# A change to a kernel

A Trainium2 kernel in raw Bass. Each change is traced through the code before it is run; then its result is given, and at the end why.

## The inputs

From the reference program:

~~~python
D_MODEL = 1024
BATCH = 1
SEQ = 512
DEPTH = 2
N_MIXERS = 2
N_RET_LAYERS = (DEPTH + 1) // 2
N_DSA_LAYERS = DEPTH // 2
D_FF = 2816
RMS_EPS = 1e-6
RET_HEADS = 4
RET_DK = D_MODEL // RET_HEADS
RET_DV = 2 * RET_DK
RET_CHUNK = 128
ROT_BASE = 10000.0
RET_IN = 2 * RET_HEADS * RET_DK + 2 * RET_HEADS * RET_DV
DSA_HEADS = 8
DSA_HEAD_DIM = D_MODEL // DSA_HEADS
DSA_Q_RANK = 256
DSA_KV_RANK = 256
IDX_HEADS = 8
IDX_DIM = 64
TOPK_MAX = 256
Q_BLOCK = 128
DSA_IN = DSA_Q_RANK + DSA_KV_RANK + IDX_DIM + IDX_HEADS
kernel_name = 'hybrid_retention_dsa_macaron'
_drawn_inputs = setup_inputs
def setup_inputs(seed: int = 0) -> dict:
    key = jax.random.key(seed)
    ks = iter(jax.random.split(key, 32))
    def w(shape, fan_in):
        return jax.random.normal(next(ks), shape, jnp.float32) * (fan_in ** -0.5)
    def gain(shape):
        return 1.0 + 0.02 * jax.random.normal(next(ks), shape, jnp.float32)
    NR, ND = N_RET_LAYERS, N_DSA_LAYERS
    return {
        'x': jax.random.normal(next(ks), (BATCH, SEQ, D_MODEL), jnp.float32),
        'norm_ffn1': gain((DEPTH, D_MODEL)),
        'w_ffn1_in': w((DEPTH, D_MODEL, 2 * D_FF), D_MODEL),
        'w_ffn1_out': w((DEPTH, D_FF, D_MODEL), D_FF),
        'norm_mix': gain((DEPTH, D_MODEL)),
        'norm_ffn2': gain((DEPTH, D_MODEL)),
        'w_ffn2_in': w((DEPTH, D_MODEL, 2 * D_FF), D_MODEL),
        'w_ffn2_out': w((DEPTH, D_FF, D_MODEL), D_FF),
        'ret_w_in': w((NR, D_MODEL, RET_IN), D_MODEL),
        'ret_w_out': w((NR, RET_HEADS * RET_DV, D_MODEL), RET_HEADS * RET_DV),
        'dsa_w_in': w((ND, D_MODEL, DSA_IN), D_MODEL),
        'dsa_q_norm': gain((ND, DSA_Q_RANK)),
        'dsa_kv_norm': gain((ND, DSA_KV_RANK)),
        'dsa_w_uq': w((ND, DSA_Q_RANK, DSA_HEADS * DSA_HEAD_DIM), DSA_Q_RANK),
        'dsa_w_qidx': w((ND, DSA_Q_RANK, IDX_HEADS * IDX_DIM), DSA_Q_RANK),
        'dsa_kidx_g': gain((ND, IDX_DIM)),
        'dsa_kidx_b': 0.02 * jax.random.normal(next(ks), (ND, IDX_DIM), jnp.float32),
        'dsa_w_uk': w((ND, DSA_KV_RANK, DSA_HEADS, DSA_HEAD_DIM), DSA_KV_RANK),
        'dsa_w_uv': w((ND, DSA_KV_RANK, DSA_HEADS, DSA_HEAD_DIM), DSA_KV_RANK),
        'dsa_w_out': w((ND, DSA_HEADS * DSA_HEAD_DIM, D_MODEL), DSA_HEADS * DSA_HEAD_DIM),
        'final_norm': gain((D_MODEL,)),
    }
def setup_inputs(seed=0):
    import zlib
    import numpy as np
    out = dict(_drawn_inputs(seed))
    spreads = {}
    factors = {'norm_ffn1': 3.043,
     'norm_ffn2': 4.071,
     'dsa_q_norm': 5.059,
     'dsa_kv_norm': 8.0,
     'dsa_kidx_g': 5.427,
     'dsa_kidx_b': 5.04,
     'final_norm': 2.95}
    for name, (base, spread) in spreads.items():
        noise = np.random.default_rng([zlib.crc32(name.encode()), seed]).standard_normal(out[name].shape)
        drawn = base * np.exp(spread * noise) if base else spread * noise
        out[name] = __import__('jax').numpy.asarray(drawn.astype(out[name].dtype))
    for name, factor in factors.items():
        out[name] = (out[name] * factor).astype(out[name].dtype)
    return out
~~~

## The kernel

This version passes the check below. Parts that the changes do not touch are left out, as marked.

~~~python
from contextlib import ExitStack
import numpy as np
import concourse.bass as bass
from concourse import mybir
P = 128
D_MODEL, SEQ, D_FF = 1024, 512, 2816
EPS = 1e-6
CHUNKS = D_MODEL // P
BLOCKS = SEQ // P
FF_TILES = D_FF // P
RET_HEADS, RET_DK, RET_DV = 4, 256, 512
ROT_BASE = 10000.0
# ... lines 13 to 22 left out
HALF_TILES = FF_TILES // 2
OUT_UNIT = HALF_TILES * P
FFN_OUT_UNITS = 2 * CHUNKS
# ... lines 26 to 33 left out
SUBLAYERS = ("ffn", "ret", "ffn", "ffn", "dsa", "ffn")
N_PRODUCTS = 7
OUT_TILES = CHUNKS // 2
OUT_STEPS = N_PRODUCTS * OUT_TILES
UNITS_OF = {"ffn": OUT_STEPS, "ret": 0, "dsa": DSA_UNITS}
FIRST_UNIT = [sum(UNITS_OF[k] for k in SUBLAYERS[:s]) for s in range(len(SUBLAYERS) + 1)]
STATS = [("norm", _s) for _s in range(len(SUBLAYERS) + 1)]
HALF_CHUNKS, HALF_SEQ = CHUNKS // 2, SEQ // 2
GROUP_TILES = 4
GROUPS = FF_TILES // GROUP_TILES
# ... lines 44 to 50 left out
TURNED = 2 + 4 * GROUPS
OUT_PRODUCTS = ("x11w11", "x12w21", "S1T1", "S2T2", "S3T3", "x22T4", "S4w22")
OUT_QUARTERS = {"x11w11": "w11", "x12w21": "w21", "S4w22": "w22"}
T_SUMS = ("S1T1", "S2T2", "S3T3", "x22T4")
T_TERMS = {"S1T1": ("w11", "w12"), "S2T2": ("S1T1", "w22"), "S3T3": ("w12", "w22"), "x22T4": ("S2T2", "w21")}
# ... lines 56 to 110 left out
def build(nc, ctx, x_in, w_ffn_in, w_ffn_out, w_ret_in, w_ret_out, w_dsa, w_dsa_idx,
          gains_in, rotary_in, decay_in, out):
    LINE = 128
    base = (nc.sbuf_base + 63) // 64 * 64
    def at(name, offset, width, dtype=FP32):
        return nc.alloc_sbuf_tensor_at(name, [P, width], dtype, offset=offset)
    def row(name, offset, widths, dtype=FP32):
        tensors = []
        for n, width in enumerate(widths):
# ... lines 120 to 132 left out
    x_at = (small_end + LINE - 1) // LINE * LINE
    chunk = 4 * SEQ
    x_res = at("x_res", x_at, CHUNKS * SEQ)
    xn_hi = at("xn_hi", x_at + CHUNKS * chunk, CHUNKS * SEQ, FP32R)
    xn_lo = at("xn_lo", x_at + 2 * CHUNKS * chunk, CHUNKS * SEQ, FP32R)
    sums_at = x_at + 3 * CHUNKS * chunk
    SUM = HALF_CHUNKS * HALF_SEQ
    s_raw = [at(f"s_raw{n}", sums_at + 8 * SUM * n + 4 * SUM, SUM) for n in range(4)]
    s_lo = [at(f"s_lo{n}", sums_at + 8 * SUM * n + 4 * SUM, SUM, FP32R) for n in range(4)]
# ... lines 142 to 148 stand in the diff
    part_hi = [at(f"part_hi{n}", part_at[n], PART, FP32R) for n in range(4)]
    part_lo = [at(f"part_lo{n}", part_at[n] + 4 * PART, PART, FP32R) for n in range(4)]
    post = room + 8 * 8192
    p1, u2, v, p5 = [[at(f"{name}_{t}", post + 4096 * n + chunk * t, SEQ) for t in range(2)]
                      for n, name in enumerate(("p1", "u2", "v", "p5"))]
    rest_gated = at("rest_gated", post + 4096, BLOCKS * 2 * P)
    square_sum = at("square_sum", post + 16384, SEQ)
    identity = at("identity", post + 16384 + chunk, P)
    ones = at("ones", post + 16384 + chunk + 4 * P, P)
    rest_at = {0: post, 2: sums_at + 16384, 3: sums_at + 16384, 5: room}
    rest_raw = {s: at(f"rest_raw{s}", a, 2 * UNIT) for s, a in rest_at.items()}
    out_size = 4 * OUT_UNIT
    place_size = 2 * out_size
# ... lines 162 to 170 stand in the diff
    assert left_size == place_size and left_lo_at[1] + left_size <= sums_at + 1024
    out_raw = {n: at(f"out_raw_{n}", a, OUT_UNIT) for n, a in place_at.items()}
    out_lo = {n: at(f"out_lo_{n}", a, OUT_UNIT, FP32R) for n, a in place_at.items()}
    out_hi = {n: at(f"out_hi_{n}", a + out_size, OUT_UNIT, FP32R) for n, a in place_at.items()}
    first_raw = [at(f"first_raw{n}", sums_at + 1024 + out_size * n, OUT_UNIT) for n in range(OUT_TILES)]
# ... lines 176 to 181 stand in the diff
    w_lo = row("w_lo", gated_at, [UNIT] * 2, FP32R)
    dsa_out_parts = [(at(f"dsa_out_hi{n}", x_at + (1 + n) * CHUNKS * chunk, UNIT, FP32R),
                      at(f"dsa_out_lo{n}", x_at + (1 + n) * CHUNKS * chunk + 4 * UNIT, UNIT, FP32R))
                     for n in range(2)]
    first_temp = at("first_temp", gated_at, CHUNKS * SEQ)
    sum_part = at("sum_part", gated_at + 12 * chunk, HALF_CHUNKS * HALF_SEQ)
    last_diagonal = at("last_diagonal", sums_at + HALF_CHUNKS * chunk, SEQ)
# ... lines 189 to 192 left out
    top = gated_at
    def place(name, width, dtype=FP32):
        nonlocal top
        t = at(name, top, width, dtype)
        top += (4 * width + 31) // 32 * 32
# ... lines 198 to 254 left out
    k_idx_hi, k_idx_lo = ([nc.alloc_sbuf_tensor_at(f"{name}{n}", [P, SEQ], FP32R, offset=k_at[i + n])
                           for n in range(2)] for name, i in (("k_idx_hi", 0), ("k_idx_lo", 2)))
    idx_copy = place("idx_copy", SEQ)
    dsa_square = place("dsa_square", SEQ)
    dsa_diagonal = place("dsa_diagonal", SEQ)
    assert top <= post + 16384
    squares_at = {"ffn": at("ffn_square", post + 3 * chunk, SEQ),
# ... lines 262 to 268 stand in the diff
    gains_loaded, rotary_loaded = sem("gains_loaded"), sem("rotary_loaded")
    x_squared = sem("x_squared")
    decay_loaded = sem("decay_loaded")
    raw_loaded = [sem(f"raw_loaded{n}") for n in range(2)] + [sem("uq_loaded")]
    w_hi_made, w_lo_made = sem("w_hi_made"), sem("w_lo_made")
    unit_done = sem("unit_done")
    half_done = sem("half_done")
    x_updated = sem("x_updated")
# ... lines 277 to 285 left out
    x_added = sem("x_added")
# ... lines 287 to 325 left out
    out_loaded = {place: sem(f"out_loaded_{place}") for place in sorted(set(OUT_PLACES))}
# ... lines 327 to 336 left out
    v_made, up1_made, up2_made = sem("v_made"), sem("up1_made"), sem("up2_made")
    gate1_summed, gate1_made, gate2_summed, gate2_made = (
        sem("gate1_summed"), sem("gate1_made"), sem("gate2_summed"), sem("gate2_made"))
    gated1_made, gated2_made = sem("gated1_made"), sem("gated2_made")
    gated_turned, gated_stored = sem("gated_turned"), sem("gated_stored")
# ... lines 342 to 374 left out
    def cols(t, i, width=SEQ):
        return t[:, bass.ts(i, width)]
    def tile(t, i):
        return t[:, i * P:(i + 1) * P]
# ... lines 379 to 402 left out
    def quarter_pair(f, quarter, dt):
        half, columns = {"w11": (0, 0), "w12": (0, 1), "w21": (1, 0), "w22": (1, 1)}[quarter]
        first = f * FFN_OUT_UNITS + 2 * (OUT_TILES * columns + dt)
        return w_ffn_out[first:first + 4].rearrange("(d h) p c -> p d h c", h=2)[:, :, half]
    def t_pair(f, name, dt):
        first = (f * len(T_SUMS) + T_SUMS.index(name)) * OUT_TILES + dt
# ... lines 409 to 422 left out
    def left_tiles(t, p, j):
        a, b = LEFT_BATCHES[p][j]
        return t[:, :].rearrange("p (n t) -> p n t", n=HALF_TILES)[:, a:b]
    def gated_tiles(t, half, tokens, a=0, b=HALF_TILES):
        tiles = t[:, :].rearrange("p (n t) -> p n t", n=FF_TILES)
        return tiles[:, HALF_TILES * half + a:HALF_TILES * half + b, HALF_SEQ * tokens:HALF_SEQ * (tokens + 1)]
    def left_raw(p, j):
        name = OUT_PRODUCTS[p]
        if name in ("S1T1", "S2T2"):
            return left_tiles(left_sum, p, j)
        half, tokens = {"x11w11": (0, 0), "x12w21": (1, 0), "S3T3": (0, 0), "x22T4": (1, 1), "S4w22": (1, 0)}[name]
        return gated_tiles(gated_raw, half, tokens, *LEFT_BATCHES[p][j])
    def left_low_of(p, j):
        name = OUT_PRODUCTS[p]
        if name in ("x11w11", "x12w21", "S1T1", "S2T2"):
# ... lines 438 to 460 stand in the diff
        return len(X_ADDS) * ffn_of(s) + x_adds(s).index(name) + 1
    def ffn_of(s):
        return SUBLAYERS[:s].count("ffn")
    def unit_loads(u):
        s = stage_of(u)
        n = u - FIRST_UNIT[s]
        before = sum(UNITS_OF[k] for k in SUBLAYERS[:s] if k != "ffn")
# ... lines 468 to 471 left out
    def w_space_free(engine, u):
        s = stage_of(u)
        n = u - FIRST_UNIT[s]
        if SUBLAYERS[s] != "ffn" and n < 2:
            engine.wait_ge(unit_done, FIRST_UNIT[s] - 2 * OUT_TILES)
# ... lines 477 to 554 left out
    def _(sp):
# ... lines 556 to 559 left out
        def load_first(u, source):
            sp.wait_ge(unit_done, FIRST_UNIT[stage_of(u)] - 2 * OUT_TILES)
# ... lines 562 to 570 left out
        def load_quad(s, g, n):
            f = ffn_of(s)
            at = {"w11": 0, "w21": 1, "w12": 2, "w22": 3}[QUADS[n]] * HALF_CHUNKS * P
            first = f * FF_TILES + GROUP_TILES * g
            source = w_ffn_in[first:first + GROUP_TILES].rearrange("u p c -> p u c")
            sp.dma_start(in_four(quad[n]), source[:, :, at:at + HALF_CHUNKS * P]).then_inc(quad_loaded[n], 16)
        for s, kind in enumerate(SUBLAYERS):
            u0, g0 = FIRST_UNIT[s], groups_before(s)
            if kind == "ffn":
# ... lines 580 to 583 left out
                elif SUBLAYERS[s - 1] == "ffn":
                    sp.wait_ge(unit_done, u0 - 2 * OUT_TILES)
                elif SUBLAYERS[s - 1] == "ret":
                    sp.wait_ge(ret_part_used, ret_product(RET_HEADS - 1, "S4w22"))
# ... lines 588 to 603 left out
                for g in range(GROUPS):
                    if g > 0:
                        sp.wait_ge(sums_made, 8 * (g0 + g))
                    load_quad(s, g, 0)
                    if g > 0:
                        sp.wait_ge(part_lo_made, parts + part_of(g - 1, PRODUCTS.index("S3T3"), 1) + 1)
                    load_quad(s, g, 1)
                    if g > 0:
                        sp.wait_ge(part_lo_made, parts + part_of(g - 1, PRODUCTS.index("S4w22"), 1) + 1)
                    load_quad(s, g, 2)
                    if g > 0:
                        sp.wait_ge(part_lo_made, parts + part_of(g - 1, PRODUCTS.index("x22T4"), 1) + 1)
# ... lines 616 to 618 left out
                for i in range(OUT_TILES):
                    last_in = "S2T2" if i < 2 else "S3T3"
                    sp.wait_ge(part_used, parts_through(f, GROUPS - 1, PRODUCTS.index(last_in)))
                    load_out_unit(i)
                for i in range(OUT_TILES, OUT_STEPS):
                    name, dt, before = out_name(i), i % OUT_TILES, out_before(i)
                    if OUT_PLACES[i] == "J":
                        sp.wait_ge(unit_done, u0 + out_count("S2T2") + OUT_TILES)
                    elif OUT_PLACES[i] == "F" and before is None:
                        sp.wait_ge(unit_done, u0 + out_count("S1T1") + OUT_TILES)
                    elif OUT_PLACES[i] in "GH" and before is None:
                        sp.wait_ge(w_lo_made, u0 + (2 if OUT_PLACES[i] == "G" else 4))
                    elif before is None:
                        sp.wait_ge(part_used, parts_through(f, GROUPS - 1, PRODUCTS.index("x22T4")))
# ... lines 633 to 637 left out
            elif kind == "ret":
                sp.wait_ge(unit_done, u0 - 2 * OUT_TILES)
# ... lines 640 to 726 left out
    def _(pool):
# ... lines 728 to 734 left out
        def sum_norm_squares(s, chunk_ready, square):
            before = squares_before(("norm", s))
            nc.gpsimd.memset(square_sum[:, :], 0.0).then_inc(squares_done, 1)
            def chunk(k):
# ... lines 739 to 751 left out
        for s, kind in enumerate(SUBLAYERS):
# ... lines 753 to 825 left out
            if kind == "ffn":
                f = ffn_of(s)
                def t_copy(name, dt):
                    first = T_TERMS[name][0]
# ... lines 830 to 837 left out
                def quads_in(g):
                    pool.wait_ge(quad_loaded[3], 16 * (GROUPS * f + g + 1))
# ... lines 840 to 862 left out
            sum_norm_squares(s + 1, lambda k: pool.wait_ge(x_updated, k + (CHUNKS * s + 1)), squares_at[kind])
        inverse_rms(("norm", len(SUBLAYERS)), r_col)
    @block.scalar
    def _(act):
        copy = ACT.Copy
        def split_unit(u, pair=0):
# ... lines 869 to 878 left out
            nc.scalar.activation(hi[:, :size], raw[:, :size], copy).then_inc(w_hi_made, 1)
        def split_part(f, h, source, ready=None):
# ... lines 881 to 884 left out
            nc.scalar.activation(in_four(part_hi[part_slot(h)]), source, copy).then_inc(part_hi_made, 1)
# ... lines 886 to 892 left out
        def split_ret(kind, h, i):
            n = ret_part(kind, h, i)
            source, of = ret_source(kind, h, i)
            if 2 <= n < 6:
                act.wait_ge(unit_done, FIRST_UNIT[SUBLAYERS.index("ret")] - (1 if n < 4 else 0))
# ... lines 898 to 901 left out
            elif kind == "g" and "T" in PRODUCTS[i // 2]:
                before = 2 * ("S1T1", "S2T2", "S3T3", "x22T4").index(PRODUCTS[i // 2])
                act.wait_ge(sums_made, 8 * (g0 + h) + before + i % 2 + 1)
            else:
                act.wait_ge(ret_quad_loaded[of], ret_load_count(of, (kind, h)))
            nc.scalar.activation(ret_part_bufs(kind, h, i)[0], source, copy).then_inc(ret_hi_made, 1)
# ... lines 908 to 910 left out
        def copy_broadcast(which, to):
            act.wait_ge(broadcast_done, broadcast_count(which))
            nc.scalar.activation(to[:, :], bank[STAT_BANK][:, :], copy).then_inc(r_ready, 1)
        def residual(s, d):
            act.wait_ge(x_updated, CHUNKS * s + 1 + d)
            stream_hi(s + 1, d)
        def scaled_copy(s, k):
            nc.scalar.activation(cols(ret_sum_part, k, HALF_SEQ), cols(x_res, HALF_CHUNKS + k)[:, HALF_SEQ:],
                                 copy, scale=gain(s, HALF_CHUNKS + k)).then_inc(x22_scaled, 1)
# ... lines 920 to 932 left out
        for s, kind in enumerate(SUBLAYERS):
            u0 = FIRST_UNIT[s]
            g0, m = groups_before(s), sums_before(s)
            last = s == len(SUBLAYERS) - 1
            if kind == "ffn":
# ... lines 938 to 943 left out
                for k in range(HALF_CHUNKS):
                    nc.scalar.activation(cols(sum_part, k, HALF_SEQ), cols(x_res, HALF_CHUNKS + k)[:, HALF_SEQ:],
                                         copy, scale=gain(s, HALF_CHUNKS + k)).then_inc(x22_scaled, 1)
# ... lines 947 to 953 left out
                def sum_hi(n):
                    nc.scalar.activation(s_hi[n][:, :], s_raw[n][:, :], copy).then_inc(s_hi_made, 1)
                def group_part(g, i, half):
                    n = {"x11w11": 0, "S1T1": 0, "S2T2": 0, "x12w21": 3, "S3T3": 1, "S4w22": 2, "x22T4": 3}
                    name = PRODUCTS[i]
                    if "T" in name:
                        before = 2 * ("S1T1", "S2T2", "S3T3", "x22T4").index(name)
                        ready = sums_made, sums0 + 8 * g + before + half + 1
                    else:
                        ready = quad_loaded[n[name]], 16 * (GROUPS * f + g + 1)
# ... lines 964 to 967 left out
                def copy_product(g, i, to, copied):
                    act.wait_ge(part_used, parts_through(f, g, i))
                    for t in range(2):
                        nc.scalar.activation(to[t][:, :], bank[(0, 4)[i] + t][:, :], copy).then_inc(copied, 1)
                def store_turned(g, half):
                    for n in range(2):
                        act.wait_ge(gated_turned, turned0 + 2 + 4 * g + 2 * half + n + 1)
# ... lines 975 to 981 stand in the diff
                        act.wait_ge(gated_turned, turned0 + n + 1)
                        nc.scalar.activation(cols(gated_raw, REST[n]), bank[6 + n][:, :], copy)\
                            .then_inc(gated_stored, 1)
                def rest_gate():
                    act.wait_ge(part_used, parts_through(f, 0, -1))
                    act.wait_ge(r_col_done, stat_count(("norm", s)))
                    for t in range(BLOCKS):
                        both = bank[(6, 7, 2, 3)[t]][:, :].rearrange("p (n a c) -> p n a c", n=2, a=2)
                        nc.scalar.activation(rest_of(t), both[:, :, 0, :], ACT.Silu, scale=r_col[:, t:t + 1])\
                            .then_inc(rest_gate_made, 1)
                def gate_1(g):
                    act.wait_ge(part_used, parts_through(f, g, PRODUCTS.index("x12w21")))
                    for t in range(2):
                        act.wait_ge(u2_made, 2 * (g0 + g) + t + 1)
                        nc.scalar.activation(p1[t][:, :], bank[t][:, :], ACT.Silu, scale=r_col[:, t:t + 1])\
                            .then_inc(gate1_made, 1)
                def gate_2(g):
                    for t in range(2):
                        act.wait_ge(gate2_summed, 2 * (g0 + g) + t + 1)
                        nc.scalar.activation(u2[t][:, :], u2[t][:, :], ACT.Silu, scale=r_col[:, 2 + t:3 + t])\
                            .then_inc(gate2_made, 1)
                def out_high(i):
                    if OUT_PLACES[i] == "A" and out_before(i) is None:
                        act.wait_ge(part_used, parts_through(f, GROUPS - 1, PRODUCTS.index("S4w22")))
                    elif OUT_PLACES[i] == "I":
                        act.wait_ge(part_used, parts_through(f, GROUPS - 1, PRODUCTS.index("S4w22")))
                        act.wait_ge(part_lo_made, parts_through(f, GROUPS - 1, PRODUCTS.index("x22T4")))
                    elif i < OUT_TILES:
                        act.wait_ge(part_used, parts_through(f, GROUPS - 1, PRODUCTS.index("x22T4")))
                        act.wait_ge(gated1_made, 2 * GROUPS * (f + 1))
                    act.wait_ge(out_loaded[OUT_PLACES[i]], loads_count(f, i))
                    raw, hi, _ = out_bufs(i)
                    nc.scalar.activation(hi[:, :], raw[:, :], copy).then_inc(w_hi_made, 1)
                def left_high(p, j):
                    name = OUT_PRODUCTS[p]
                    if name == "x11w11":
                        act.wait_ge(sums_made, sums0 + 8 * GROUPS)
                        act.wait_ge(part_lo_made, parts_through(f, GROUPS - 1, PRODUCTS.index("S3T3")))
                        if j > 0:
                            act.wait_ge(part_lo_made, parts_through(f, GROUPS - 1, PRODUCTS.index("S4w22")))
                        act.wait_ge(gated_stored, turned0 + 2 + 4 * 3)
                    elif name == "x12w21":
                        act.wait_ge(unit_done, u0 + OUT_PLACES.index("I") + 1)
                        act.wait_ge(gated_stored, turned0 + TURNED - 2)
                    else:
                        act.wait_ge(unit_done, u0 + out_count(OUT_PRODUCTS[p - 2]) + OUT_TILES)
# ... lines 1028 to 1031 left out
                def square(k):
                    done = squares_before(("norm", s + 1))
                    act.wait_ge(x_updated, CHUNKS * s + 1 + k)
# ... lines 1035 to 1053 left out
                for g in range(GROUPS):
# ... lines 1055 to 1068 left out
                    if g > 0:
                        act.wait_ge(gated1_made, 2 * (GROUPS * f + g))
# ... lines 1071 to 1159 left out
            elif kind == "ret":
                def sum_hi(n, made):
                    act.wait_ge(s_made, 13 * m + made)
                    raw = ret_s2 if n == 1 else s_raw[n]
                    nc.scalar.activation(s_hi[n][:, :], raw[:, :], copy).then_inc(s_hi_made, 1)
# ... lines 1165 to 1382 left out
    def _(dve):
# ... lines 1384 to 1388 left out
        def link(instruction):
            dve.wait_ge(vector_step, count_step(instruction))
# ... lines 1391 to 1443 left out
        def first_s2(s, k):
            dve.wait_ge(s_made, 13 * sums_before(s) + k + 1)
            nc.vector.scalar_tensor_tensor(
                cols(ret_s2, k, HALF_SEQ), cols(x_res, k)[:, :HALF_SEQ],
                minus_gains[:, bass.ds(s * CHUNKS + k, 1)],
                cols(s_raw[0], k, HALF_SEQ), ALU.mult, ALU.add).then_inc(s_made, 1)
# ... lines 1450 to 1459 left out
        for s, kind in enumerate(SUBLAYERS):
            u0 = FIRST_UNIT[s]
            g0, m = groups_before(s), sums_before(s)
# ... lines 1463 to 1466 left out
            if kind == "ffn":
# ... lines 1468 to 1479 left out
                def make_s2():
                    for k in range(HALF_CHUNKS):
                        dve.wait_ge(s_made, 13 * m + k + 1)
                        nc.vector.scalar_tensor_tensor(
                            cols(s_raw[1], k, HALF_SEQ), cols(x_res, k)[:, :HALF_SEQ], minus_gain(k),
                            cols(s_raw[0], k, HALF_SEQ), ALU.mult, ALU.add).then_inc(s_made, 1)
# ... lines 1486 to 1513 left out
                def add_quads(g, to, other, after, summed=None, halves=range(2)):
                    dve.wait_ge(quad_loaded[to], 16 * (GROUPS * f + g + 1))
                    dve.wait_ge(quad_loaded[other], 16 * (GROUPS * f + g + 1))
                    for half in halves:
                        if after is not None:
                            dve.wait_ge(part_lo_made, PARTS * f + part_of(g, after, half) + 1)
                        if summed is not None:
                            dve.wait_ge(sums_made, 8 * (g0 + g) + 2 * summed + half + 1)
                        nc.vector.tensor_tensor(quad_half(to, half), quad_half(to, half),
                                                quad_half(other, half), ALU.add).then_inc(sums_made, 1)
                def rest_gated_tiles():
                    for t in range(BLOCKS):
                        both = bank[(6, 7, 2, 3)[t]][:, :].rearrange("p (n a c) -> p n a c", n=2, a=2)
# ... lines 1527 to 1530 left out
                def make_u2(g):
                    count = 2 * (g0 + g)
                    dve.wait_ge(part_used, parts_through(f, g, PRODUCTS.index("S2T2")))
                    if g == 0:
                        dve.wait_ge(gated_turned, TURNED * f + 2)
                    else:
                        dve.wait_ge(gated2_made, 2 * (GROUPS * f + g))
# ... lines 1538 to 1541 left out
                def make_u3(g):
                    count = 2 * (g0 + g)
                    dve.wait_ge(part_used, parts_through(f, g, PRODUCTS.index("S3T3")))
# ... lines 1545 to 1548 left out
                def make_v(g):
                    count = 2 * (g0 + g)
                    dve.wait_ge(gated_turned, TURNED * f + 2 + 4 * g)
# ... lines 1552 to 1561 left out
                def up_1(g):
                    count = 2 * (g0 + g)
                    dve.wait_ge(part_used, parts_through(f, g, PRODUCTS.index("S4w22")))
                    for t in range(2):
                        dve.wait_ge(v_made, count + t + 1)
                        nc.vector.tensor_tensor(v[t][:, :], bank[4 + t][:, :], v[t][:, :], ALU.add)\
                            .then_inc(up1_made, 1)
                def sum_gate_2(g):
                    count = 2 * (g0 + g)
                    dve.wait_ge(part_used, parts_through(f, g, PRODUCTS.index("x22T4")))
                    for t in range(2):
                        dve.wait_ge(up2_made, count + t + 1)
                        nc.vector.tensor_tensor(u2[t][:, :], bank[2 + t][:, :], u2[t][:, :], ALU.add)\
                            .then_inc(gate2_summed, 1)
                def gated_1(g):
                    count = 2 * (g0 + g)
                    for t in range(2):
                        dve.wait_ge(up1_made, count + t + 1)
# ... lines 1580 to 1600 left out
                def sum_left(name):
                    x11, x12 = gated_tiles(gated_raw, 0, 0), gated_tiles(gated_raw, 1, 0)
                    x21, x22 = gated_tiles(gated_raw, 0, 1), gated_tiles(gated_raw, 1, 1)
                    total = left_sum[:, :].rearrange("p (n t) -> p n t", n=HALF_TILES)
                    to, a, b, op = {"S1": (total, x21, x22, ALU.subtract), "S2": (total, total, x11, ALU.subtract),
                                    "S3": (x11, x11, x21, ALU.subtract), "S4": (x12, x12, total, ALU.add)}[name]
                    if name == "S1":
                        dve.wait_ge(gated_stored, TURNED * (f + 1))
                    elif name == "S2":
                        dve.wait_ge(left_lo_made, left_count(f, OUT_PRODUCTS.index("S1T1"), 1))
# ... lines 1611 to 1613 left out
                def add_square(k):
                    done = squares_before(("norm", s + 1))
                    dve.wait_ge(chunk_squared, CHUNKS * f + k + 1)
                    first = chunk_square[0]
                    if k > 1:
                        dve.wait_ge(squares_done, done + k - 1)
                        first = square_sum
                    nc.vector.tensor_tensor(square_sum[:, :], first[:, :], chunk_square[k % 2][:, :], ALU.add)\
# ... lines 1622 to 1635 stand in the diff
                        done.then_inc(x_added, 1)
                if s > 0 and not after_ffn:
                    rest(s, 1)
                make_s1()
# ... lines 1640 to 1735 left out
                dve.wait_ge(x_added, x_added_count(s, "x11 P1 a"))
# ... lines 1737 to 1739 left out
                dve.wait_ge(x_added, x_added_count(s, "x11 P1 b"))
# ... lines 1741 to 1764 left out
                dve.wait_ge(x_added, x_added_count(s, "x22 P5 0"))
# ... lines 1766 to 1768 left out
                dve.wait_ge(x_added, x_added_count(s, f"x22 P5 {pieces(s, 'Z')[-1][0]}"))
# ... lines 1770 to 1788 left out
                dve.wait_ge(x_added, x_added_count(s, "x12 P6 b"))
# ... lines 1790 to 1830 left out
            elif kind == "ret":
# ... lines 1832 to 1857 left out
                def rotate(h, kind):
                    to, first = ((q_rot, 4), (k_rot, 2))["qk".index(kind)]
# ... lines 1860 to 1894 left out
                def decay_scores(h):
                    dve.wait_ge(decay_loaded, 16 * (h + 1))
                    for j in (0, 1, 3, 2):
                        width = SEQ - P * j
# ... lines 1899 to 1914 left out
                def add_product(h, name, ready, to, result, other=None):
                    first = {"S2T2": 2, "x12w21": 0, "S3T3": 2, "S4w22": 4, "x22T4": 2}[name]
# ... lines 1917 to 2057 left out
            else:
# ... lines 2059 to 2132 left out
                for c in range(IDX_HEADS):
# ... lines 2134 to 2139 left out
                    else:
                        dve.wait_ge(weighted, c)
                        nc.vector.scalar_tensor_tensor(scores_of(b), part, head_w, scores_of(b),
                                                       ALU.mult, ALU.add).then_inc(weighted, 1)
# ... lines 2144 to 2193 left out
                def early_update(d):
                    dve.wait_ge(early_out_done, d + 1)
                    to = cols(x_res, d)[:, :HALF_SEQ]
                    nc.vector.tensor_tensor(to, early_out(), to, ALU.add).then_inc(early_updated, 1)
                def late_update(d):
                    to = cols(x_res, d)[:, HALF_SEQ:]
                    nc.vector.tensor_tensor(to, late_out(d), to, ALU.add).then_inc(x_updated, 1)
# ... lines 2201 to 2250 left out
    def _(pe):
        mm = nc.tensor.matmul
        def product(to, slot, at, hi, lo, start, stop, width=P, of=None):
# ... lines 2254 to 2257 left out
        def product_of_parts(to, hi, lo, slot, kk, start, stop, joins=False):
# ... lines 2259 to 2266 left out
        def from_stream(to, slot, first_tile, ready=None):
# ... lines 2268 to 2273 left out
        def sum_over_features(which):
            pe.wait_ge(squares_done, squares_before(which) + square_ops(which))
            for b in range(BLOCKS):
                done = mm(bank[stat_bank(which)][:, b:b + 1], tile(square_sum, b), ones[:, :1], start=True,
                          stop=True)
            done.then_inc(stat_done, 1)
        def broadcast(which):
            pe.wait_ge(diagonal_done, broadcast_count(which))
            mm(bank[STAT_BANK][:, :], ones[:, :], ret_diagonal[:, :], start=True, stop=True)\
                .then_inc(broadcast_done, 1)
        pe.wait_ge(consts_made, 4)
        for n in range(14):
            mm(bank[STAT_BANK][:, :P], identity[:, :], ones[:, :], start=True, stop=True)
        for s, kind in enumerate(SUBLAYERS):
# ... lines 2288 to 2293 stand in the diff
                for h in range(REST_PARTS):
                    pe.wait_ge(part_lo_made, parts0 + h + 1)
                    for kk in range(2):
                        k = 2 * h + kk
# ... lines 2298 to 2305 left out
                def left(name, k, t):
# ... lines 2307 to 2309 left out
                    k, t = {"x11": (k, t), "x12": (HALF_CHUNKS + k, t), "x22": (HALF_CHUNKS + k, 2 + t)}[name[:3]]
                    return tile(xn_hi, k * BLOCKS + t), tile(xn_lo, k * BLOCKS + t)
                def group_product(g, i):
                    name = PRODUCTS[i]
                    to = {"x11w11": 0, "x12w21": 0, "S2T2": 2, "S3T3": 2, "x22T4": 2, "S1T1": 4, "S4w22": 4}[name]
                    for half in range(2):
                        h = part_of(g, i, half)
                        pe.wait_ge(part_lo_made, parts0 + h + 1)
                        for kk in range(2):
                            k = 2 * half + kk
                            if name == "S3T3" and g == 0:
                                pe.wait_ge(s_lo_made, 7 * m + (2 if s == 0 else 3) + k + 1)
                            for t in range(2):
                                hi, lo = left(name, k, t)
                                joins = name == "x12w21"
                                done = product_of_parts(bank[to + t][:, :], hi, lo, part_slot(h), kk,
                                                        k == 0 and not joins, k == HALF_CHUNKS - 1, joins)
# ... lines 2327 to 2330 left out
                        for t in range(BLOCKS):
                            done = nc.tensor.transpose(tile(bank[6 + n], t), tile(rest_gated, 2 * t + n),
                                                       identity[:, :])
                        done.then_inc(gated_turned, 1)
# ... lines 2335 to 2345 stand in the diff
                    count = 2 * (g0 + g)
                    if g > 0:
                        pe.wait_ge(gate1_made, count)
                    group_product(g, 0)
                    if g > 0:
                        turn(g - 1, 0)
                    if g > 0:
                        pe.wait_ge(up1_made, count)
# ... lines 2354 to 2357 left out
                    if g > 0:
                        turn(g - 1, 1)
                        pe.wait_ge(gate2_summed, count)
# ... lines 2361 to 2368 left out
                    pe.wait_ge(p5_copied, count + 2)
                    group_product(g, 5)
                    pe.wait_ge(u3_made, count + 2)
                    group_product(g, 6)
# ... lines 2373 to 2386 stand in the diff
                        pe.wait_ge(x_added, x_added_count(s, f"x12 P6 {ab}"))
                    elif name == "x22T4":
                        pe.wait_ge(x_added, x_added_count(s, f"x22 P7 {ab}"))
# ... lines 2390 to 2409 stand in the diff
                    out_step(i)
                    if i in (0, 2):
                        turn(GROUPS - 1, i // 2)
            elif kind == "ret":
                def project(h, kind):
                    first = (4, 2)["qk".index(kind)]
                    for i in range(2):
# ... lines 2417 to 2419 left out
                        for k in range(CHUNKS):
                            if n == 0:
                                pe.wait_ge(xn_lo_made, CHUNKS * s + k + 1)
                            done = product(bank[first + i][:, :], None, k * P, cols(xn_hi, k), cols(xn_lo, k),
# ... lines 2424 to 2484 left out
                def head_out(h, d):
# ... lines 2486 to 2489 left out
                    if d >= 4 and h == RET_HEADS - 1:
                        pe.wait_ge(x_updated, CHUNKS * s + d - 3)
# ... lines 2492 to 2499 left out
                for h in range(RET_HEADS):
                    if h > 0:
                        pe.wait_ge(up1_made, 2 * (g0 + h))
# ... lines 2503 to 2524 left out
                    pe.wait_ge(p1_copied, 2 * (g0 + h) + 2)
                    group_product(h, 3)
                    pe.wait_ge(u2_made, 2 * (g0 + h) + 2)
                    group_product(h, 4)
                    pe.wait_ge(p5_copied, 2 * (g0 + h) + 2)
                    group_product(h, 5)
                    pe.wait_ge(u3_made, 2 * (g0 + h) + 2)
# ... lines 2532 to 2534 left out
                pe.wait_ge(up1_made, 2 * (g0 + RET_HEADS))
                for d in range(CHUNKS):
                    if d == 2:
                        pe.wait_ge(gate2_summed, 2 * (g0 + RET_HEADS))
# ... lines 2539 to 2761 left out
        for at in (0, qk):
# ... lines 2763 to 2810 left out
~~~

## The check

Each version is built for the chip and then run in the instruction-level simulator with its race detector on. The run must end, and the outputs must be finite and agree with the reference within bounds. A version can fail by a data race, a semaphore race, a deadlock, NaN or inf, wrong values, a read of memory that it has not written, or a refusal by the build. The simulator fills memory that was never written with NaN and refuses most reads of bytes that still belong to an earlier tile. The race detector takes semaphore waits and drains, with what follows from them, as order. Queue order serves between TensorE's matmuls and transposes, except in the row-tile case below; on another engine it does not order a compute instruction's write after an earlier compute instruction's read, whatever the distance. It also counts as data races, when nothing orders them, two engines on one PSUM bank and 32-partition quadrant, reads included; two matmuls from different row tiles of one tiling mode into one bank and quadrant; and two Pool instructions in which different Q7 cores both read or both write the same 16 partitions, the cores being counted from each operand's start partition. A wait on an engine's compute instruction covers its earlier compute instructions. Most reads of SBUF or PSUM bytes last written under another tensor's name are refused, padding included.

## Change 1, to the kernel above

~~~diff
--- before.py
+++ after.py
@@ -142,7 +142,6 @@
     s_hi = [at(f"s_hi{n}", sums_at + 8 * SUM * n, SUM, FP32R) for n in range(4)]
     gated_at = sums_at + 4 * 8 * SUM
     gated_raw = at("gated_raw", gated_at, FF_TILES * SEQ)
-    gated_lo = at("gated_lo", gated_at, FF_TILES * SEQ, FP32R)
     room = gated_at + FF_TILES * chunk
     quad = [at(f"quad_{name}", room + 8192 * n, UNIT) for n, name in enumerate(QUADS)]
     part_at = [room + 4 * 8192 + 8192 * n for n in (2, 3, 1, 0)]
@@ -162,9 +161,7 @@
     stream_at = x_at + CHUNKS * chunk
     left_size = 4 * HALF_TILES * HALF_SEQ
     left_lo_at = (room + left_size, stream_at + 2 * place_size)
-    left_hi = [at(f"left_hi{n}", a, HALF_TILES * HALF_SEQ, FP32R)
-               for n, a in enumerate((room, room + 2 * left_size))]
-    left_lo = [at(f"left_lo{n}", a, HALF_TILES * HALF_SEQ, FP32R) for n, a in enumerate(left_lo_at)]
+    left_hi_at = (room, room + 2 * left_size)
     place_at = {"A": room + 3 * left_size, "B": room + 4 * left_size, "C": room + 5 * left_size,
                 "D": stream_at, "E": stream_at + place_size, "F": left_lo_at[0], "I": room + 2 * left_size,
                 "G": sums_at + 1024, "H": sums_at + 1024 + place_size, "J": left_lo_at[1]}
@@ -176,6 +173,14 @@
     assert sums_at + 1024 + OUT_TILES * out_size <= gated_at
     left_sum_at = place_at["C"] + place_size
     left_sum = at("left_sum", left_sum_at, HALF_TILES * HALF_SEQ)
+    arena_at = left_lo_at[1]
+    arena_width = (left_hi_at[1] + left_size - arena_at) // 4
+    left_arena = at("left_arena", arena_at, arena_width, FP32R)
+    def of_arena(offset, width):
+        return left_arena[:, (offset - arena_at) // 4:(offset - arena_at) // 4 + width]
+    left_hi = [of_arena(a, HALF_TILES * HALF_SEQ) for a in left_hi_at]
+    left_lo = [of_arena(a, HALF_TILES * HALF_SEQ) for a in left_lo_at]
+    gated_lo = of_arena(gated_at, FF_TILES * SEQ)
     assert left_sum_at + left_size <= post + 16384
     w_raw = row("w_raw", sums_at, [UNIT] * 2)
     w_hi = row("w_hi", sums_at + 2 * 4 * UNIT, [UNIT] * 2, FP32R)
@@ -262,7 +267,8 @@
                   "ret": ret_square, "dsa": dsa_square}
     chunk_square = [at(f"chunk_square{n}", post + chunk * (2 + n), SEQ) for n in range(2)]
     t_sums = nc.dram_tensor("t_sums", (SUBLAYERS.count("ffn") * len(T_SUMS) * OUT_TILES, P, OUT_UNIT), FP32).ap()
-    bank = [ctx.enter_context(nc.psum_tensor(f"bank{n}", [P, SEQ], FP32)) for n in range(8)]
+    banks = ctx.enter_context(nc.psum_tensor("banks", [P, 8 * SEQ], FP32))
+    bank = [banks[:, SEQ * n:SEQ * (n + 1)] for n in range(8)]
     def sem(name):
         return ctx.enter_context(nc.semaphore(name))
     x_loaded = [sem(f"x_loaded{n}") for n in range(CHUNKS)]
@@ -438,23 +444,30 @@
             return left_tiles(left_lo[p % 2], p, j)
         half, tokens = {"S3T3": (0, 0), "x22T4": (1, 1), "S4w22": (1, 0)}[name]
         return gated_tiles(gated_lo, half, tokens, *LEFT_BATCHES[p][j])
-    def left_low_tile(p, k):
+    def left_low_at(p, k):
         name = OUT_PRODUCTS[p]
         if name in ("x11w11", "x12w21", "S1T1", "S2T2"):
-            return cols(left_lo[p % 2], k, HALF_SEQ)
+            return left_lo_at[p % 2] + 4 * HALF_SEQ * k
         half, tokens = {"S3T3": (0, 0), "x22T4": (1, 1), "S4w22": (1, 0)}[name]
-        return cols(gated_lo, HALF_TILES * half + k)[:, HALF_SEQ * tokens:HALF_SEQ * (tokens + 1)]
+        return gated_at + chunk * (HALF_TILES * half + k) + 4 * HALF_SEQ * tokens
+    def left_parts(p, k):
+        both = sorted([left_hi_at[p % 2] + 4 * HALF_SEQ * k, left_low_at(p, k)])
+        return bass.AP(left_arena, (both[0] - arena_at) // 4,
+                       [[arena_width, P], [(both[1] - both[0]) // 4, 2], [1, HALF_SEQ]])
+    def left_low_tile(p, k):
+        return bass.AP(left_arena, (left_low_at(p, k) - arena_at) // 4, [[arena_width, P], [1, HALF_SEQ]])
+    def one_width(s, chain, dt):
+        return chain == "Z" and s == len(SUBLAYERS) - 1 and dt == OUT_TILES - 1
     def chain_of(p):
         return {"x12w21": "V", "S1T1": "Z", "S4w22": "Z"}.get(OUT_PRODUCTS[p], "Y")
     def pieces(s, chain):
         return [(0, 2), (2, 3), (3, 4)] if chain == "Z" and s == len(SUBLAYERS) - 1 else [(0, 2), (2, 4)]
+    def upper_banks(s):
+        return (4, 5, 6, 7) if s + 1 < len(SUBLAYERS) and SUBLAYERS[s + 1] == "ret" else (6, 7, 4, 5)
     def out_bank(s, chain, dt):
-        if chain == "Z" and s == len(SUBLAYERS) - 1 and dt == OUT_TILES - 1:
-            return 6, 0
-        first = {"Y": 0, "V": 2, "Z": 4}[chain]
-        if s + 1 < len(SUBLAYERS) and SUBLAYERS[s + 1] == "ret":
-            first = {"Y": 0, "V": 4, "Z": 2}[chain]
-        return first + dt // 2, dt % 2
+        return dt if chain == "Y" else upper_banks(s)[dt]
+    def turned_bank(s, g, half, n):
+        return 6 + n if g < GROUPS - 1 else upper_banks(s)[2 * half + n]
     def x_adds(s):
         return [n for n in X_ADDS if "P5" not in n][:4] + [f"x22 P5 {a}" for a, _ in pieces(s, "Z")] + X_ADDS[6:]
     def x_added_count(s, name):
@@ -975,7 +988,8 @@
                         to = gated_raw[:, :].rearrange("p (n t) -> p n t", n=FF_TILES)
                         first = GROUP_TILES * g + 2 * n
                         nc.scalar.activation(to[:, first:first + 2, HALF_SEQ * half:HALF_SEQ * (half + 1)],
-                                             bank[6 + n][:, :].rearrange("p (n t) -> p n t", n=2), copy)\
+                                             bank[turned_bank(s, g, half, n)].rearrange("p (n t) -> p n t", n=2),
+                                             copy)\
                             .then_inc(gated_stored, 1)
                 def store_rest():
                     for n in range(2):
@@ -1622,14 +1636,17 @@
                         .then_inc(squares_done, 1)
                 def add_out(name, p, piece, part, factor):
                     (a, b), chain = piece, chain_of(p)
-                    n, first = out_bank(s, chain, a)
+                    n = out_bank(s, chain, a)
                     columns, tokens = {"x11": (0, 0), "x12": (1, 0), "x21": (0, 1), "x22": (1, 1)}[name]
                     x = x_res[:, :].rearrange("p (k t) -> p k t", k=CHUNKS)
                     to = x[:, OUT_TILES * columns + a:OUT_TILES * columns + b,
                            HALF_SEQ * tokens:HALF_SEQ * (tokens + 1)]
-                    made = bank[n][:, :].rearrange("p (d t) -> p d t", d=2)[:, first:first + b - a]
+                    made = banks[:, SEQ * n:SEQ * (n + b - a)].rearrange("p (d i t) -> p d i t", d=b - a, i=2)
                     dve.wait_ge(unit_done, u0 + OUT_TILES * p + b)
-                    done = nc.vector.scalar_tensor_tensor(to, made, factor, to, ALU.mult, ALU.add)
+                    done = nc.vector.scalar_tensor_tensor(to, made[:, :, 0], factor, to, ALU.mult, ALU.add)
+                    if not one_width(s, chain, a):
+                        link(done)
+                        done = nc.vector.scalar_tensor_tensor(to, made[:, :, 1], factor, to, ALU.mult, ALU.add)
                     if part is None:
                         done.then_inc(x_updated, b - a)
                     else:
@@ -2288,6 +2305,8 @@
             u0 = FIRST_UNIT[s]
             g0, m = groups_before(s), sums_before(s)
             norm = ("norm", s)
+            if s > 0 and SUBLAYERS[s - 1] == "ffn":
+                pe.wait_ge(x_updated, CHUNKS * (s - 1) + OUT_TILES + 2)
             if kind == "ffn":
                 f = ffn_of(s)
                 parts0 = PARTS * f
@@ -2335,11 +2354,13 @@
                 def turn(g, half):
                     from_, made = ((v, gated1_made), (p5, gated2_made))[half]
                     pe.wait_ge(made, 2 * (GROUPS * f + g + 1))
+                    if g == GROUPS - 1:
+                        pe.wait_ge(up1_made, 2 * (g0 + GROUPS))
                     for n in range(2):
                         pe.wait_ge(gated_stored, TURNED * f + 4 * g + 2 * half + n + 1)
                         for m in range(2):
                             for t in range(2):
-                                done = nc.tensor.transpose(tile(bank[6 + n], 2 * m + t),
+                                done = nc.tensor.transpose(tile(bank[turned_bank(s, g, half, n)], 2 * m + t),
                                                            tile(from_[t], 2 * n + m), identity[:, :])
                         done.then_inc(gated_turned, 1)
                 for g in range(GROUPS):
@@ -2373,14 +2394,19 @@
                 def out_step(i):
                     p, dt = i // OUT_TILES, i % OUT_TILES
                     name, chain = OUT_PRODUCTS[p], chain_of(p)
-                    n, first = out_bank(s, chain, dt)
                     piece = next(q for q in pieces(s, chain) if q[0] <= dt < q[1])
                     ab = "ab"[dt // 2]
-                    if name == "x11w11":
+                    if name == "x11w11" and dt == 0:
                         pe.wait_ge(gate1_made, 2 * (g0 + GROUPS))
+                    elif name == "x11w11" and dt == 2:
+                        pe.wait_ge(gate2_summed, 2 * (g0 + GROUPS))
                     elif name == "x12w21" and dt == 0:
                         pe.wait_ge(up1_made, 2 * (g0 + GROUPS))
-                        pe.wait_ge(gate2_summed, 2 * (g0 + GROUPS))
+                        pe.wait_ge(gated_stored, TURNED * (f + 1) - 2)
+                    elif name == "x12w21" and dt == 2:
+                        pe.wait_ge(gated_stored, TURNED * (f + 1))
+                    elif name == "S1T1":
+                        pe.wait_ge(x_added, x_added_count(s, f"x11 P2 {ab}"))
                     elif name == "S2T2":
                         pe.wait_ge(x_added, x_added_count(s, f"x11 P1 {ab}"))
                     elif name == "S3T3":
@@ -2390,20 +2416,24 @@
                     elif name == "S4w22":
                         pe.wait_ge(x_added, x_added_count(s, f"x22 P5 {piece[0]}"))
                     pe.wait_ge(w_lo_made, u0 + i + 1)
-                    to = cols(bank[n], first, HALF_SEQ)
-                    opens = name in ("x11w11", "x12w21", "S1T1") and dt == piece[0]
-                    closes = dt == piece[1] - 1
-                    joins = name in ("S2T2", "S3T3", "x22T4", "S4w22")
+                    both = bank[out_bank(s, chain, dt)]
+                    to = cols(both, 0, HALF_SEQ)
+                    opens = name in ("x11w11", "x12w21", "S1T1")
+                    joins = not opens
                     _, hi, lo = out_bufs(i)
                     batches = [a for a, _ in LEFT_BATCHES[p]]
                     for k in range(HALF_TILES):
                         if dt == 0 and k in batches:
                             pe.wait_ge(left_lo_made, left_count(f, p, batches.index(k)))
-                        left_hi_k, left_lo_k = cols(left_hi[p % 2], k, HALF_SEQ), left_low_tile(p, k)
-                        first_in, last_in = opens and k == 0, closes and k == HALF_TILES - 1
+                        left_hi_k = cols(left_hi[p % 2], k, HALF_SEQ)
+                        first_in, last_in = opens and k == 0, k == HALF_TILES - 1
                         w_hi_k, w_lo_k = hi[:, k * P:(k + 1) * P], lo[:, k * P:(k + 1) * P]
-                        mm(to, w_hi_k, left_hi_k, start=first_in, stop=False, skip_group_check=joins)
-                        mm(to, w_hi_k, left_lo_k, start=False, stop=False, skip_group_check=joins)
+                        if one_width(s, chain, dt):
+                            mm(to, w_hi_k, left_hi_k, start=first_in, stop=False, skip_group_check=joins)
+                            mm(to, w_hi_k, left_low_tile(p, k), start=False, stop=False, skip_group_check=joins)
+                        else:
+                            mm(both.rearrange("p (n t) -> p n t", n=2), w_hi_k, left_parts(p, k),
+                               start=first_in, stop=False, skip_group_check=joins)
                         done = mm(to, w_lo_k, left_hi_k, start=False, stop=last_in, skip_group_check=joins)
                     done.then_inc(unit_done, 1)
                 for i in range(OUT_STEPS):
~~~

### Trace

1. The hunks in order.
- `gated_lo`, `left_hi` and `left_lo` stop being tensors and become slices of a new FP32R tensor `left_arena`; `left_hi_at` is added.
- `bank` becomes eight slices of one PSUM tensor `banks`.
- `left_low_at`, `left_parts`, `one_width` and `upper_banks` are new; `out_bank` now gives one bank per `dt`; `turned_bank` is new.
- `store_turned` reads `turned_bank`.
- `add_out` adds two half-banks with a `link` between.
- PE gains a stage-start wait on `x_updated`.
- `turn` gains a wait on `up1_made` and new banks.
- `out_step` gets new waits, and one 512-wide matmul replaces two 256-wide ones.

2. Arena addresses. Take X = `x_at`. `HALF_TILES` is 11, so `left_size` = 4·11·256 = 11264 and `place_size` = 2·4·1408 = 11264. Then `stream_at` = X+16384, `left_lo_at[1]` = X+38912, `sums_at` = X+49152, `gated_at` = X+81920, `room` = X+126976. `left_hi_at` = (X+126976, X+149504) and `left_lo_at[0]` = X+138240. The arena runs from X+38912 to X+160768, which is 30464 elements. Every slice keeps its former address, and all lie inside it.

3. Is the step of `left_parts` encodable? The Trainium skill's SBUF page gives a 16-bit `step_elem`, with 32768 refused.
- p even with `left_lo`: 11264/4 = 2816.
- p = 1, 3: (149504−38912)/4 = 27648.
- p = 4: (45056+1024k−2048k)/4, at most 11264.
- p = 5: hi at X+149504+1024k, low at `gated_at`+2048(11+k)+1024; k=0 gives 44032/4 = 11008.
- p = 6: k=0 gives (45056−22528)/4 = 5632; k=10 gives 12288/4 = 3072.
All are positive and below 32768. Dim 0 steps `arena_width`, exactly one row, and the second step stays inside the row. Legal.

4. Does `sorted` mix up the halves? For odd p the low part comes first, so it lands in columns 0–255 and high in 256–511. `add_out` adds both `made[:, :, 0]` and `made[:, :, 1]`, and `w_lo_k × left_hi_k` goes to half 0. The sum is w_hi·hi + w_hi·lo + w_lo·hi either way.

5. Are the bytes read under the name they were written with? The writers use `left_hi`, `left_lo` and `gated_lo`, all slices of `left_arena`, and the readers are APs on `left_arena`. `gated_raw` is still read under its own name before `gated_lo` overwrites it. `pe.wait_ge(left_lo_made, left_count(...))` stands before the first `left_parts` of each batch, and each matmul k reads tile k of both parts. Ready.

6. PSUM groups. The first matmul of an opening step has `start=True` over all 512 columns, so both halves are overwritten. The stop is on half 0 only. Does the group check object? Before, the group started on half 0 at `dt == piece[0]` and stopped on half 1 at the last `dt`, so it was already tolerant of halves within a bank. Each bank now holds one `dt`, so no second `first_mm` clears a live neighbour. N = 512 fp32 is one bank, the limit in the PSUM page of the Trainium skill. For `one_width` (last layer, Z, dt 3) both products S1T1 and S4w22 write only half 0, and `add_out` reads only half 0.

7. Y chain, banks 0–3. x11w11 dt 0 waits for `gate1_made`, the last reader of banks 0 and 1. dt 2 waits for `gate2_summed`, the last reader of banks 2 and 3. Could the earlier `gate2_summed` wait (i=2, formerly i=4) hang? `sum_gate_2(4)` needs `part_used` through x22T4, already issued, and `up2_made`. `turn(4, 1)`, right after i=2, already needs `gated2_made`. No new cycle is visible.

8. Last-group transposes. `GROUPS` = 5. For s = 2, 3, 5 half 0 uses banks 6, 7 and half 1 uses 4, 5; for s = 0 the reverse. Banks 4, 5 were last read by `up_1(4)`, and `turn` now waits on `up1_made`; `gated_1` waits on it before `gated1_made` anyway, so nothing is blocked afresh. Banks 6, 7 need stores 17 and 18, i.e. group 3's half 1: for half 0 n=0 the wait is 16+0+1 = 17; for s = 0 half 1 waits 19 and 20, which is stronger. `store_turned` reads the same function's bank. Closed.

9. V chain on the upper banks. x12w21 dt 0 waits `TURNED*(f+1) - 2` = 20 for f=0: two rest stores, sixteen of groups 0–3, two of half 0. dt 2 waits 22. Each covers the bank pair it writes. ACT must reach `store_turned(4, 1)` before it blocks on step 6 or later; that ACT order is in lines left out, while `sum_left("S1")` also needs all 22.

10. Z reuses V's banks: S1T1 opens on the banks of x12w21. New wait: `x_added_count(s, f"x11 P2 {ab}")`, a for dt 0 and 1, b for dt 2 and 3. DVE adds pairs (0,2) and (2,4), so each wait covers the read of the pair. Does the name exist, and does DVE reach P2 before waiting on S1T1? The four names before P5 in `x_adds` fit P1 a, b and P2 a, b, but the list and most of DVE lines 1640–1764 are left out. The list puts P2 before P5, and P5 is S1T1's own result. No printed line holds P2 behind S1T1.

11. Later joins. S2T2 waits P1, S3T3 waits P6, x22T4 waits P7, S4w22 waits P5 by piece. In the last layer dt 2 names piece 2 and dt 3 names piece 3, matching `pieces`. The reader of every joined bank is ordered before the write.

12. `add_out`. For pair a=0 with (6,7,4,5), n=6 and the slice is 2048 wide over banks 6, 7; for a=2 n=4, banks 4, 5. `made[:, :, 0]` is [P, 2, 256], matching `to`. One input is PSUM and one SBUF, and one instruction may read several banks. The second add reads and rewrites `to`; `link(done)` waits for the first. Only the second raises `x_updated` or `x_added`, so both bank reads are covered by those counts.

13. Next stage. P3's pieces are the last adds, into x12, with `x_updated` at 6 after piece a and 8 after piece b. The new wait is 8(s−1)+6, so banks 0–3 and the first upper pair are free.
- s=3 (ffn): the rest products write 6, 7, 2, 3, all free. S1T1's bank 4 comes after all chunks have entered the rest products, needing `x_updated` 8 through ACT's `residual`.
- s=1 (ret): q goes to 4, 5, piece a's banks; 6, 7 hold piece b, and q runs over all eight chunks first.
- s=4 (dsa): its first writes are left out.
The wait itself needs only steps PE has issued, so it cannot hang.

14. The end after s=5 is not covered by the new wait. Z's banks there move from 4, 5, 6 to 6, 7, 4, 5. The last matmuls of the statistics need all squares, hence `x_updated` 48. Any early transposes into bank 7 would be in lines left out; nothing printed shows one.

15. Weighing. Addresses, steps, sums and bank handovers close. The riskiest new access is S1T1's opening write onto V's banks, closed by the `x11 P2` wait. Residual doubt sits in hidden tail and DVE order: a PSUM conflict first, a cycle second. The forecast is a pass.

Verdict before the run: it passes the check (chance of passing: 71 in 100).

### Result

The version passed the check.

## Why change 1 passed

A near version read memory that it had not written, or went out of bounds:

~~~text
RuntimeError: Attempt to read data for sbuf tensor left_arena_141 (id: 98) accessed memory that's potentially conflicting with
  - left_hi0_102 (line 116, 
~~~

From that version to this one:

~~~diff
--- before.py
+++ after.py
@@ -143,5 +143,4 @@
     gated_at = sums_at + 4 * 8 * SUM
     gated_raw = at("gated_raw", gated_at, FF_TILES * SEQ)
-    gated_lo = at("gated_lo", gated_at, FF_TILES * SEQ, FP32R)
     room = gated_at + FF_TILES * chunk
     quad = [at(f"quad_{name}", room + 8192 * n, UNIT) for n, name in enumerate(QUADS)]
@@ -164,6 +163,4 @@
     left_lo_at = (room + left_size, stream_at + 2 * place_size)
     left_hi_at = (room, room + 2 * left_size)
-    left_hi = [at(f"left_hi{n}", a, HALF_TILES * HALF_SEQ, FP32R) for n, a in enumerate(left_hi_at)]
-    left_lo = [at(f"left_lo{n}", a, HALF_TILES * HALF_SEQ, FP32R) for n, a in enumerate(left_lo_at)]
     place_at = {"A": room + 3 * left_size, "B": room + 4 * left_size, "C": room + 5 * left_size,
                 "D": stream_at, "E": stream_at + place_size, "F": left_lo_at[0], "I": room + 2 * left_size,
@@ -177,6 +174,12 @@
     left_sum_at = place_at["C"] + place_size
     left_sum = at("left_sum", left_sum_at, HALF_TILES * HALF_SEQ)
-    arena_width = (left_sum_at - x_at) // 4
-    left_arena = at("left_arena", x_at, arena_width, FP32R)
+    arena_at = left_lo_at[1]
+    arena_width = (left_hi_at[1] + left_size - arena_at) // 4
+    left_arena = at("left_arena", arena_at, arena_width, FP32R)
+    def of_arena(offset, width):
+        return left_arena[:, (offset - arena_at) // 4:(offset - arena_at) // 4 + width]
+    left_hi = [of_arena(a, HALF_TILES * HALF_SEQ) for a in left_hi_at]
+    left_lo = [of_arena(a, HALF_TILES * HALF_SEQ) for a in left_lo_at]
+    gated_lo = of_arena(gated_at, FF_TILES * SEQ)
     assert left_sum_at + left_size <= post + 16384
     w_raw = row("w_raw", sums_at, [UNIT] * 2)
@@ -450,8 +453,8 @@
     def left_parts(p, k):
         both = sorted([left_hi_at[p % 2] + 4 * HALF_SEQ * k, left_low_at(p, k)])
-        return bass.AP(left_arena, (both[0] - x_at) // 4,
+        return bass.AP(left_arena, (both[0] - arena_at) // 4,
                        [[arena_width, P], [(both[1] - both[0]) // 4, 2], [1, HALF_SEQ]])
     def left_low_tile(p, k):
-        return bass.AP(left_arena, (left_low_at(p, k) - x_at) // 4, [[arena_width, P], [1, HALF_SEQ]])
+        return bass.AP(left_arena, (left_low_at(p, k) - arena_at) // 4, [[arena_width, P], [1, HALF_SEQ]])
     def one_width(s, chain, dt):
         return chain == "Z" and s == len(SUBLAYERS) - 1 and dt == OUT_TILES - 1
~~~

The change lets one matmul stream two operand blocks, high and low, through a single access pattern on `left_arena`. The easiest place to break is the name under which those bytes were last written: the check refuses most reads of bytes last written under another tensor's name.

What keeps it right is that every part is now a slice of the tensor that is read: `left_hi = [of_arena(a, HALF_TILES * HALF_SEQ) for a in left_hi_at]`, the same for `left_lo`, and `gated_lo = of_arena(gated_at, FF_TILES * SEQ)`. The writers go through those names and `left_parts` reads `left_arena`.

The near version kept `at(f"left_hi{n}", ...)`, `at(f"left_lo{n}", ...)` and `at("gated_lo", ...)` as tensors of their own and laid `left_arena` over them. Its message names exactly that pair: a read of `left_arena_141` conflicting with `left_hi0_102`. Its arena also began at `x_at`; the new bounds run from `left_lo_at[1]` to the end of `left_hi_at[1]`, and since `left_parts` uses the same `arena_at`, the addresses are unchanged. The message points to the naming, not the start.

The rule comes from the check's text and the message. The bytes are the same either way, so harm on a chip is unlikely (not run).

The trace in hindsight. Step 5 decided it: writers and readers share `left_arena`. Step 2's addresses and step 3's element steps (2816, 27648, 11008, 5632, 3072) recount correctly.

One false number stands in step 12: the slice of `banks` for a pair is 2·`SEQ` = 1024 columns wide, not 2048; the shape [P, 2, 256] of `made[:, :, 0]` and the banks named there are right. One step was not shown in full, 13: "S1T1's bank 4 comes after all chunks have entered the rest products". Under `group_product`, S1T1 and S4w22 both go to 4, but `upper_banks(2)` is (6, 7, 4, 5), so piece b holds 4 and 5 as the step needs; the order of the rest products against `group_product` and the wait of `residual` before them are printed only in part, so that closing was inferred, not shown.

Steps 9, 10, 13 and 14 leaned on left-out lines. The pass settles, for the simulator only, the doubts on ACT order, P2 before S1T1, the dsa stage and the tail.

To carry over. When separate tensors are to be read by one access pattern spanning them, check that every writer goes through a slice of the tensor being read, and that base offset and row width use the same origin.
